# A change to a kernel

A Trainium2 kernel in Tile for eight cores. Each change is traced through the code before it is run; then its result is given, and at the end why.

## The inputs

From the reference program:

~~~python
D_MODEL = 1024
BATCH = 1
SEQ = 1024
DEPTH = 1
GRID_W = 64
D_MIX = D_MODEL
GDN_WIDTH = D_MIX // 2
NA_WIDTH = D_MIX - GDN_WIDTH
GDN_HEAD_DIM = 128
GDN_HEADS = GDN_WIDTH // GDN_HEAD_DIM
NA_HEAD_DIM = 64
NA_HEADS = NA_WIDTH // NA_HEAD_DIM
CONV_WIDTH = 5
GDN_CHUNK = 64
GDN_CONV_CH = 3 * GDN_WIDTH
NA_WIN_R = 8
NA_WIN_C = 16
NA_QBLK_C = 16
NA_KSPAN_C = NA_QBLK_C + NA_WIN_C
D_FF = 4 * D_MODEL
DEEPNORM_ALPHA = (2 * DEPTH) ** 0.25
DEEPNORM_BETA = (8 * DEPTH) ** -0.25
LN_EPS = 1e-5
RMS_EPS = 1e-6
SPLIT_POINTS = (3 * GDN_WIDTH, 4 * GDN_WIDTH, 4 * GDN_WIDTH + 2 * GDN_HEADS, 4 * GDN_WIDTH + 4 * GDN_HEADS)
D_IN = 4 * GDN_WIDTH + 4 * GDN_HEADS + 3 * NA_WIDTH
kernel_name = "hybrid_gdn_natten_deepnorm_encoder"
_first_inputs = setup_float32
_narrow_inputs = setup_float32
~~~

## The kernel

This version passes the check below. Parts that the changes do not touch are left out, as marked.

~~~python
import math
from contextlib import ExitStack
import ml_dtypes
import numpy as np
import concourse.bass as bass
from concourse import mybir
from concourse import replica_groups as rgp
F32 = mybir.dt.float32
BF = mybir.dt.bfloat16
ACT = mybir.ActivationFunctionType
ALU = mybir.AluOpType
AX = mybir.AxisListType
PSUM = bass.MemoryType.PSUM
T = 1024
D = 1024
NT = 8
ALPHA = 2 ** 0.25
LN_EPS = 1e-5
RMS_EPS = 1e-6
NEGBIG = -1e30
PAD = 160
RL1 = 2 * PAD + 465
SPANS = (0, 8, 24, 32)
def input_shard_spec():
    return {}
def _na_valid(own_reversed):
    t = np.arange(T)
    act = T - 1 - t if own_reversed else t
    r, c = act // 64, act % 64
    r0 = np.clip(r - 4, 0, 8)
    c0 = np.clip(c - 8, 0, 48)
    rv = (r[None, :] >= r0[:, None]) & (r[None, :] < r0[:, None] + 8)
    cv = (c[None, :] >= c0[:, None]) & (c[None, :] < c0[:, None] + 16)
    return rv & cv
def _na_masks():
    out = np.zeros((2, 128, 3, 384), np.float32)
    for d in range(2):
        v = _na_valid(bool(d))
        for ti, j in enumerate((0, 1, 3)):
            q = np.arange(8)[:, None] * 64 + 16 * j + np.arange(16)[None, :]
            k = np.arange(12)[:, None] * 64 + SPANS[j] + np.arange(32)[None, :]
            m = v[q.reshape(-1)][:, k.reshape(-1)]
            assert (m.sum(1) == 128).all()
            out[d, :, ti, :] = np.where(m, 0.0, NEGBIG)[::-1]
    return out.reshape(2, 128, 3 * 384)
NROW = 50
def _consts():
# ... lines 48 to 67 left out
    for d in range(2):
        for r in range(15):
            rp[d, r, (r // 5) * 5 + 4 - r % 5 if d == 1 else r] = 1.0
    bf = ml_dtypes.bfloat16
    return cb.astype(bf), cf.astype(np.float32), perm.astype(bf), rp.astype(bf)
def kernel(tc, ins, outs):
    with ExitStack() as st:
        _body(tc, ins, outs, st)
def _body(tc, ins, outs, st):
    nc = tc.nc
    pe, act, dve, pool, sp = nc.tensor, nc.scalar, nc.vector, nc.gpsimd, nc.sync
    GROUPS = [list(range(8))]
# ... lines 80 to 85 left out
    NCB = cb.shape[1]
    ET = mybir.EngineType
# ... lines 88 to 91 left out
    def pl(name, side, bufs=1, stack=None, **kw):
        return (stack or st).enter_context(tc.tile_pool(name=name, bufs=bufs, side=side, **kw))
    ps = st.enter_context(tc.tile_pool(name="ps", bufs=1, space=PSUM))
    P1 = pl("persist", "left")
    WB = pl("wbuf", "left", bufs=3)
    projst, mixst, lnst = ExitStack(), ExitStack(), ExitStack()
    EA = pl("early", "left", stack=projst)
    MB = pl("mixb", "right", stack=mixst)
    LN = pl("lnin", "right", stack=lnst)
    TAGS = {"A": 2, "G": 4, "N": 1, "O": 1}
    def bank(name, dt=F32, tag="A"):
        return ps.tile([128, 512 if dt == F32 else 1024], dt, name=name, tag=tag, bufs=TAGS[tag])
    def v3(ap, c=128):
        return ap.rearrange("p (a c) -> p a c", c=c)
    def v2(ap):
        return ap.rearrange("p a c -> p (a c)")
    def bc(ap, n=128):
        return ap.unsqueeze(2).to_broadcast([128, ap.shape[1], n])
    x = ins["x"][0]
    w_in = ins["w_in"][0]
    cbt = P1.tile([128, NCB], BF, name="cbt")
# ... lines 113 to 116 left out
    cft = P1.tile([128, 512], F32, name="cft")
    tri, sl, ones_f, flip_f = [cft[:, 128 * i:128 * i + 128] for i in range(4)]
    pm = P1.tile([128, 128], BF, name="pm")
    rowsA = P1.tile([16, 128], BF, name="rowsA")
    rowsC = P1.tile([15, 128], BF, name="rowsC")
    rows = P1.tile([NROW, 128], BF, name="rows")
    perm_rows = P1.tile([15, 15], BF, name="perm_rows")
    al2 = P1.tile([128, 16], BF, name="al2")
    WQ, WK, WV, WNQ, WNK, WNV, WAB = [128 * i for i in range(7)]
    wraw = EA.tile([128, 8, 784], BF, name="wraw")
    spq = [None]
    in_manual = [False]
    def after(ins, other):
        tc.add_manual_dep(ins.ins, other.ins.name, mybir.DependencyInfo(mybir.DependencyClass.Sync, mybir.DependencyReason.DATA), reason="order of loads")
    def spd(out, in_):
        if spq[0] is None or in_manual[0]:
            spq[0] = sp.dma_start(out=out, in_=in_)
        else:
            with tc.issue_after(spq[0].ins):
                spq[0] = sp.dma_start(out=out, in_=in_)
        return spq[0]
    def wcol(dst, off, width=128):
        spd(wraw[:, :, dst:dst + width], w_in[:, bass.ds(off, width)].rearrange("(k p) f -> p k f", p=128))
    wz = EA.tile([128, 8, 512], BF, name="wz")
    xt = [LN.tile([128, D], BF, name=f"xt{i}") for i in range(6)]
    rps = LN.tile([1, 4 * RL1], BF, name="rps")
    bias = MB.tile([128, 6, 384], BF, name="bias")
    bmask = EA.tile([128, 3, 384], BF, name="bmask")
    strip = nc.dram_tensor("rp_strip", [2 * RL1], BF)
    dj = nc.dram_tensor("rp_cols", [2, 3, 16, 19, 32], BF)
    Zt = [[MB.tile([128, 4, 128], BF, name=f"Z{n}_{h}") for h in range(2)] for n in range(1, 7)]
    wlt = [[MB.tile([128, 4, 128], BF, name=f"wl{n}_{h}") for h in range(2)] for n in range(1, 7)]
    eye4 = eye.unsqueeze(1).to_broadcast([128, 4, 128])
    def const(name, v):
        t = P1.tile([128, 1], F32, name=name)
        dve.memset(t[:], v)
        return t
    def x_load(i):
        spd(xt[i][:], x[bass.ds(dr * ((7 - 2 * i) * 128) + i * 128, 128), :])
# ... lines 156 to 179 left out
    def vec_dmas():
        for s in (1, 2, 0):
            pool.dma_start(out=rowsC[5 * s:5 * s + 5, :], in_=ins["conv_w"][0, :, bass.ds(hd * 128 + s * 512, 128)])
        pool.dma_start(out=perm_rows[:], in_=h_rp[bass.ds(dr, 1)].rearrange("a p f -> (a p) f"))
        src = ins["rpb"].rearrange("l h r c -> l h (r c)")[0, bass.ds(hd * 2, 2), :]
        pool.dma_start(out=v3(rps[:], RL1)[:, 0:2, PAD:PAD + 465], in_=src.unsqueeze(0))
        pool.dma_start(out=rows[0:1, :], in_=ins["gdn_norm_g"][:, :])
    def vec_dmas2():
        pool.dma_start(out=rows[1:33, :], in_=ins["b1"][0].rearrange("(k p) -> k p", p=128))
        pool.dma_start(out=rows[33:34, 0:64], in_=ins["na_norm_g"][:, :])
        pool.dma_start(out=rows[33:34, 64:128], in_=ins["na_norm_g"][:, :])
        pool.dma_start(out=rows[34:42, :], in_=ins["ln1_g"][0].rearrange("(k p) -> k p", p=128))
        pool.dma_start(out=rows[42:50, :], in_=ins["ln1_b"][0].rearrange("(k p) -> k p", p=128))
    def flip_rpb():
        r4 = v3(rps[:], RL1)
        pool.tensor_copy(out=r4[:, 2:4, PAD:PAD + 465], in_=r4[:, 0:2, PAD:PAD + 465][:, :, ::-1])
        spd(strip[:].unsqueeze(0), rps[0:1, bass.ds(dr * 2 * RL1, 2 * RL1)])
    def dj_dmas():
        a0 = strip[:]
        for h in range(2):
            for ti, sh in enumerate((0, 8, 16)):
                spd(dj[h, ti], bass.AP(a0.tensor, h * RL1 + PAD - sh, [[1, 16], [31, 19], [1, 32]]))
    bias_last = []
    def bias_dmas():
        dj0 = dj[:]
        for h in range(2):
            for ti in range(3):
                bias_last.append(spd(bias[:, h * 3 + ti, :], bass.AP(dj0.tensor, (h * 3 + ti) * 16 * 608, [[32, 8], [608, 16], [1, 384]])))
    def part(ap, n, odd):
        return ap.rearrange("p i (m two b) -> p i m two b", two=2, b=1 << n)[:, :, :, odd, :]
    def zinit():
        for n in range(1, 7):
            for h in range(2):
                pool.tensor_copy(out=part(Zt[n - 1][h][:], n, 1), in_=part(eye4, n, 1))
    def wlinit():
        for n in range(1, 7):
            for h in range(2):
                pool.memset(part(wlt[n - 1][h][:], n, 0), 0.0)
    cols = P1.tile([128, 65], F32, name="cols")
    colsb = P1.tile([128, 15], BF, name="colsb")
    cols1a = P1.tile([128, 16], F32, name="cols1a")
    dg = EA.tile([128, 15, 128], BF, name="dg")
    def taps():
        pcols = bank("pcols", tag="N")
        pe.matmul(pcols[:, 0:15], lhsT=rowsC[:], rhs=perm_rows[:], start=True, stop=True)
        dve.tensor_copy(out=colsb[:], in_=pcols[:, 0:15])
        for s in (1, 2, 0):
            pool.tensor_tensor(out=dg[:, 5 * s:5 * s + 5, :], in0=eye.unsqueeze(1).to_broadcast([128, 5, 128]),
                               in1=colsb[:, 5 * s:5 * s + 5].unsqueeze(2).to_broadcast([128, 5, 128]), op=ALU.mult)
    def other_cols():
        pcols = bank("pcols2", tag="N")
        pe.matmul(pcols[:, 0:NROW], lhsT=rows[:], rhs=eye[0:NROW, 0:NROW], start=True, stop=True)
        dve.tensor_copy(out=cols[:, 15:65], in_=pcols[:, 0:NROW])
        dve.tensor_scalar(out=cols1a[:], in0=cols[:, 49:65], scalar1=ALPHA, scalar2=None, op0=ALU.mult)
    colsA = P1.tile([128, 16], F32, name="colsA")
    xT = EA.tile([128, 8, 768], BF, name="xT")
    mvs, rss, pts = {}, {}, {}
    def ln_stats(i):
        mv = LN.tile([128, 2], F32, name=f"mv{i}")
        bs = LN.tile([128, 2, 6], F32, name=f"bs{i}")
        rs = LN.tile([128, 1], F32, name=f"rs{i}")
# ... lines 241 to 243 left out
        if i == 5:
            rv = LN.tile([128, 1], F32, name="rv5")
            dve.tensor_scalar(out=rv[:], in0=mv[:, 1:2], scalar1=LN_EPS, scalar2=None, op0=ALU.add)
            pool.tensor_tensor(out=rs[:], in0=rv[:], in1=mhalf[:], op=ALU.pow)
            mvs[i], rss[i] = mv, rs
# ... lines 249 to 252 left out
    def ln_stats_act(i):
        mv = LN.tile([128, 2], F32, name=f"mv{i}")
        rs = LN.tile([128, 1], F32, name=f"rs{i}")
        jk = LN.tile([128, D], BF, name="jk", tag="jk", bufs=1)
        act.activation(out=jk[:], in_=xt[i][:], func=ACT.Copy, scale=-1.0 / D, accum_out=mv[:, 0:1])
        act.activation(out=jk[:], in_=xt[i][:], func=ACT.Square, bias=mv[:, 0:1], accum_out=mv[:, 1:2])
        act.activation(out=rs[:], in_=mv[:, 1:2], func=ACT.Ln, scale=1.0 / D, bias=epsln[:])
        act.activation(out=rs[:], in_=rs[:], func=ACT.Exp, scale=-0.5)
        mvs[i], rss[i] = mv, rs
        negated.add(i)
    negated = set()
    def ln_apply_a(i):
        xn = LN.tile([128, D], BF, name="xn", tag="xn", bufs=4)
        dve.tensor_scalar(out=xn[:], in0=xt[i][:], scalar1=mvs[i][:, 0:1], scalar2=rss[i][:], op0=ALU.add if i in negated else ALU.subtract, op1=ALU.mult)
        xns[i] = xn
    xns = {}
    def ln_apply(i):
        ln_apply_a(i)
        ln_apply_t(i)
    def ln_apply_t(i):
        xn = xns[i]
        gp, a = i // 4, i % 4
        if a == 0:
            pts[gp] = [bank(f"pt{gp}{m}", BF, tag=tg) for m, tg in enumerate("GGGG" if gp == 0 else "AA")]
        w = 512 if gp == 0 else 256
        per = 2 if gp == 0 else 4
        for k in range(8):
            o = (k % per) * w + a * 128
            pe.transpose(pts[gp][k // per][:, o:o + 128], xn[:, k * 128:(k + 1) * 128], pm[:])
    def ln_evac(gp, k, on_act):
        w = 512 if gp == 0 else 256
        per = 2 if gp == 0 else 4
        src = pts[gp][k // per][:, (k % per) * w:(k % per) * w + w]
        o = xT[:, k, gp * 512:gp * 512 + w]
        if on_act:
            act.activation(out=o, in_=src, func=ACT.Identity, scale=colsA[:, k:k + 1], bias=colsA[:, 8 + k:9 + k])
        else:
            dve.tensor_scalar(out=o, in0=src, scalar1=colsA[:, k:k + 1], scalar2=colsA[:, 8 + k:9 + k], op0=ALU.mult, op1=ALU.add)
    def proj(off, lo, n, tag="A"):
        p = bank("pj", tag=tag)
        for m, k in enumerate((0, 2, 1, 4, 3, 5, 6, 7)):
            pe.matmul(p[:, 0:n], lhsT=wraw[:, k, off:off + 128], rhs=xT[:, k, lo:lo + n], start=(m == 0), stop=(m == 7))
        return p
    hx = [EA.tile([128, 516], BF, name=f"hx{s}") for s in range(3)]
    own = [MB.tile([128, 512], BF, name=f"own{s}") for s in range(3)]
    snd = [MB.tile([128, 512], BF, name=f"snd{s}") for s in range(3)]
    rcv = [MB.tile([128, 512], BF, name=f"rcv{s}") for s in range(3)]
    abx = P1.tile([128, 4, 16], F32, name="abx")
    ext = P1.tile([128, 4, 16], F32, name="ext")
    gbt = P1.tile([128, 4, 16], F32, name="gbt")
    nea = P1.tile([128, 8], F32, name="nea")
    gbo = P1.tile([128, 2, 4], F32, name="gbo")
    absel = P1.tile([128, 4, 2], F32, name="absel")
    absnd = P1.tile([128, 4, 2], F32, name="absnd")
    abrcv = P1.tile([128, 4, 2], F32, name="abrcv")
    SEC = (WQ, WK, WV)
    def ab_prep():
        act.activation(out=nea[:], in_=al2[:, 0:8], func=ACT.Exp)
    def ab_proj():
        p = bank("pab", tag="O")
        for i in range(4):
            for k in range(8):
                pe.matmul(p[:, i * 16:(i + 1) * 16], lhsT=xT[:, k, i * 128:(i + 1) * 128], rhs=wraw[:, k, WAB:WAB + 16], start=(k == 0), stop=(k == 7))
        pab = v3(p[:, 0:64], 16)
        dve.tensor_tensor(out=abx[:, :, 0:8], in0=pab[:, :, 0:8], in1=al2[:, 8:16].unsqueeze(1).to_broadcast([128, 4, 8]), op=ALU.add)
        dve.tensor_scalar(out=ext[:, :, 8:16], in0=pab[:, :, 8:16], scalar1=-1.0, scalar2=80.0, op0=ALU.mult, op1=ALU.min)
        dve.scalar_tensor_tensor(out=ext[:, :, 0:8], in0=abx[:, :, 0:8], scalar=-1.0, in1=abx[:, :, 0:8], op0=ALU.mult, op1=ALU.min)
    def ab_act():
        act.activation(out=ext[:], in_=ext[:], func=ACT.Exp)
        act.activation(out=abx[:, :, 8:16], in_=ext[:, :, 0:8], func=ACT.Ln, bias=1.0)
    def ab_fin():
        dve.tensor_scalar(out=gbt[:, :, 8:16], in0=ext[:, :, 8:16], scalar1=1.0, scalar2=None, op0=ALU.add)
        dve.reciprocal(out=gbt[:, :, 8:16], in_=gbt[:, :, 8:16])
        dve.scalar_tensor_tensor(out=gbt[:, :, 0:8], in0=abx[:, :, 0:8], scalar=0.0, in1=abx[:, :, 8:16], op0=ALU.max, op1=ALU.add)
        dve.scalar_tensor_tensor(out=gbt[:, :, 0:8], in0=gbt[:, :, 0:8], scalar=-1.0, in1=nea[:].unsqueeze(1).to_broadcast([128, 4, 8]), op0=ALU.mult, op1=ALU.mult)
        peer = hd + 4 - dr * 4
        for e in range(2):
            dve.tensor_copy(out=absel[:, :, e:e + 1], in_=gbt[:, :, bass.ds(peer + 8 * e, 1)])
        for e in range(2):
            dve.tensor_copy(out=gbo[:, e, :], in_=gbt[:, :, bass.ds(pid + 8 * e, 1)].rearrange("p a b -> p (a b)"))
    def ab_flip():
        p = bank("pabf", tag="O")
        pe.matmul(p[:, 0:8], lhsT=flip_f, rhs=absel[:].rearrange("p a b -> p (a b)"), start=True, stop=True)
        dve.tensor_copy(out=absnd[:], in_=v3(p[:, 0:8], 2)[:, ::-1, :])
    def section_proj(s):
        p = proj(SEC[s], 0, 512, tag="G")
        if s == 1:
            dve.tensor_copy(out=hx[s][:, 2:514], in_=p[:])
        else:
            act.copy(out=hx[s][:, 2:514], in_=p[:])
    xh2 = EA.tile([128, 8, 2], BF, name="xh2")
    def halo_x():
        for m in range(2):
            o = xh2[:, 4 * m:4 * m + 4, :]
            g_, b_ = [colsA[:, c + 4 * m:c + 4 * m + 4].unsqueeze(2).to_broadcast([128, 4, 2]) for c in (0, 8)]
            t = EA.tile([128, 4, 2], F32, name=f"xh2f{m}")
            dve.tensor_tensor(out=t[:], in0=v3(pts[1][m][:], 256)[:, :, 0:2], in1=g_, op=ALU.mult)
            dve.tensor_tensor(out=o, in0=t[:], in1=b_, op=ALU.add)
    def halos():
        p = bank("phalo", tag="N")
        for s in (1, 2, 0):
            for k in range(8):
                pe.matmul(p[:, 2 * s:2 * s + 2], lhsT=wraw[:, k, SEC[s]:SEC[s] + 128], rhs=xh2[:, k, :], start=(k == 0), stop=(k == 7))
        for s in (1, 2, 0):
            dve.tensor_copy(out=hx[s][:, 514:516], in_=p[:, 2 * s:2 * s + 2])
    silu = {}
    def section_conv(s):
        p = bank("pconv", tag="G")
        for tap in range(5):
            pe.matmul(p[:], lhsT=dg[:, 5 * s + tap, :], rhs=hx[s][:, tap:tap + 512], start=(tap == 0), stop=(tap == 4))
        act.activation(out=own[s][:], in_=p[:], func=ACT.Silu)
        silu[s] = dve.tensor_copy(out=snd[s][:], in_=own[s][:, ::-1])
    GBL = {}
    def sm(name, n=4, dt=F32):
        return P1.tile([128, n], dt, name=name)
    bet, exs, ngc, Es, egs = {}, {}, {}, {}, {}
    gtm = [[MB.tile([128, 4, 128], BF, name=f"gt{h}{m}", tag=f"gt{m}", bufs=1) for m in range(2)] for h in range(2)]
    def gates0(h, g, beta):
        ghb, glo = sm(f"ghb{h}", 4, BF), sm(f"glo{h}")
        first = dve.tensor_copy(out=ghb[:], in_=g)
        dve.tensor_tensor(out=glo[:], in0=g, in1=ghb[:], op=ALU.subtract)
        for i in range(4):
            dve.tensor_scalar(out=gtm[h][0][:, i, :], in0=tri_b, scalar1=g[:, i:i + 1], scalar2=None, op0=ALU.mult)
        for i in range(4):
            dve.tensor_scalar(out=gtm[h][1][:, i, :], in0=tri_b, scalar1=glo[:, i:i + 1], scalar2=None, op0=ALU.mult)
        bet[h] = beta
        return first
    def gates1(h, g):
# ... lines 381 to 385 left out
        E_, eg = MB.tile([128, 4, 128], BF, name=f"E{h}"), MB.tile([128, 4, 128], BF, name=f"eg{h}")
# ... lines 387 to 389 left out
        pe.matmul(p[:], lhsT=sl_b, rhs=gl, start=False, stop=False)
        pe.matmul(v3(p[:]), lhsT=eye, rhs=neg.unsqueeze(1).to_broadcast([128, 4, 128]), start=False, stop=True)
        act.activation(out=ex[:], in_=pgc[:, 0:12], func=ACT.Exp)
        act.activation(out=v2(E_[:]), in_=p[:], func=ACT.Exp)
# ... lines 394 to 400 left out
    OWN = P1.tile([128, 8, 128], BF, name="OWN")
    xaT = P1.tile([128, 8, 128], BF, name="xaT")
    zs = P1.tile([128, 512], BF, name="zs")
    def own_tokens():
        own_tile = nc.s_assert_within(hd + dr * (3 - hd * 2), 0, 3)
        pool.tensor_copy(out=OWN[:], in_=xT[:].rearrange("p k (a c) -> p k a c", c=128)[:, :, bass.ds(own_tile, 1), :].rearrange("p k a c -> p k (a c)"))
    zc = P1.tile([128, 512], F32, name="zc")
    ze = P1.tile([128, 512], F32, name="ze")
    def gate_mm():
        pz = bank("pz", tag="G")
        for e in range(4):
            for k in range(8):
                pe.matmul(pz[:, e * 128:(e + 1) * 128], lhsT=wz[:, k, e * 128:(e + 1) * 128], rhs=OWN[:, k, :], start=(k == 0), stop=(k == 7))
        act.copy(out=zc[:], in_=pz[:])
        pool.tensor_scalar(out=ze[:], in0=zc[:], scalar1=-80.0, scalar2=None, op0=ALU.max)
    def gate_act(m):
        if m == 0:
            act.activation(out=ze[:], in_=ze[:], func=ACT.Exp, scale=-1.0)
        elif m == 1:
            act.activation(out=ze[:], in_=ze[:], func=ACT.Ln, bias=1.0)
        else:
            act.activation(out=ze[:], in_=ze[:], func=ACT.Exp, scale=-1.0)
    def ch(s, n):
        return own[s][:, n * 128:(n + 1) * 128] if n < 4 else rcv[s][:, (n - 4) * 128:(n - 3) * 128]
    def hs_(s, h):
        return own[s][:] if h == 0 else rcv[s][:]
    ss = P1.tile([128, 16], F32, name="ss")
    bp, kds, rinv = sm("bp", 8), sm("kds", 8), sm("rinv", 8)
    rk = sm("rk", 8)
    sqs = {}
    def sumsq_a(s, h):
        sq = sqs[s, h] = MB.tile([128, 512], BF, name="sq", tag="sq", bufs=2)
        dve.tensor_tensor(out=sq[:], in0=hs_(s, h), in1=hs_(s, h), op=ALU.mult)
    def sumsq_b(s, h, col):
        sq = sqs[s, h]
        p = bank("pss", tag="N")
        for i in range(4):
            pe.matmul(p[:, i:i + 1], lhsT=sq[:, i * 128:(i + 1) * 128], rhs=ones_b[:, 0:1], start=True, stop=True)
        dve.tensor_scalar(out=ss[:, col:col + 4], in0=p[:, 0:4], scalar1=RMS_EPS if s == 1 else 0.0, scalar2=None, op0=ALU.add)
    def sumsq(s, h, col):
        sumsq_a(s, h)
        sumsq_b(s, h, col)
    pkk = {}
    def start_a(h):
        c4 = slice(4 * h, 4 * h + 4)
        dve.reciprocal(out=bp[:, c4], in_=ss[:, c4])
        dve.tensor_tensor(out=bp[:, c4], in0=bp[:, c4], in1=bet[h], op=ALU.mult)
    def start_kk(h):
        p = pkk[h] = bank("pkk", tag="G")
        for i in range(4):
            pe.matmul(p[:, i * 128:(i + 1) * 128], lhsT=ch(1, 4 * h + i), rhs=ch(1, 4 * h + i), start=True, stop=True)
    vT = MB.tile([128, 12, 64], BF, name="vT")
    def na_v():
        p = proj(WNV, 0, 512, tag="G")
        act.copy(out=v2(vT[:, 0:8, :]), in_=p[:])
    epsln = const("epsln", LN_EPS)
    epso = const("epso", 128.0 * RMS_EPS * RMS_EPS)
# ... lines 458 to 472 left out
        def warm(n):
            for _ in range(n):
                pe.matmul(dummy[:], lhsT=eye, rhs=cbt[:, 0:512], start=True, stop=True)
# ... lines 476 to 518 left out
    def peer_of(arm, rank):
        src = rgp.logical_to_physical_core_id(arm.logical)
        dst = rgp.logical_to_physical_core_id(arm.logical - arm.logical % 8 + rank)
        return rgp.CoreAddress.from_physical(dst), rgp.get_dma_mask_from_physical(src, dst)
    with tc.collective(replica_groups=GROUPS, shared_outs=[abrcv[:]] + [r_[:] for r_ in rcv], sems=4, stream="pair", alternate_barrier_sems=True) as cc:
        cnt = None
        for arm in tc.SwitchCoreId([ET.Pool], n=128):
# ... lines 526 to 528 left out
            kw = dict(pid=to.pnc, routing_id=to.rid, dma_engine_mask=mask)
            cc.remote_dma(abrcv[:], absnd[:], remote_sem=cc.sems[3], **kw)
            for s in (1, 2, 0):
                cc.remote_dma(rcv[s][:], snd[s][:], remote_sem=cc.sems[s], **kw)
        cc.wait_inc(cc.sems[3], cnt, acquire=[abrcv[:]])
        for s in (1, 2, 0):
            cc.wait_inc(cc.sems[s], cnt, acquire=[rcv[s][:]])
    rcvd = P1.tile([128, 1], BF, name="rcvd")
    wout = P1.tile([128, 8, 1024], BF, name="wout")
# ... lines 538 to 540 left out
    def load_w(P, which, c):
        if which == 1:
            t = P.tile([128, 8, 512], BF, name=f"w1c{c}", tag="wc")
            spd(t[:], w1v[:, :, c * 512:(c + 1) * 512])
            w1c.append(t)
        else:
            t = P.tile([128, 4, 1024], BF, name=f"w2c{c}", tag="wc")
            spd(t[:], w2v[:, 4 * c:4 * c + 4, :])
            w2c.append(t)
# ... lines 550 to 564 left out
    GB = pl("gdn", "right", stack=mixst, reuse_waits="tile")
    def t1k(name, **kw):
        return GB.tile([128, 4, 128], BF, name=name, **kw)
    def lev(n):
        return lvm[:, n * 128:(n + 1) * 128].unsqueeze(1).to_broadcast([128, 4, 128])
    def pp(ap, n):
        return ap.rearrange("p (i m b) -> p i m b", i=4, b=1 << n)
    wt = [t1k(f"wt{h}") for h in range(2)]
    X = [t1k(f"X{h}") for h in range(2)]
    XT = [t1k(f"XT{h}") for h in range(2)]
# ... lines 575 to 578 left out
    MT = [t1k(f"MT{h}") for h in range(2)]
    QP = [t1k(f"QP{h}") for h in range(2)]
    r = [GB.tile([128, 4, 256], BF, name=f"r{h}") for h in range(2)]
    uw = [GB.tile([128, 4, 256], BF, name=f"uw{h}") for h in range(2)]
    def start_wt(h):
        p = pkk[h]
        for i in range(4):
            dve.scalar_tensor_tensor(out=wt[h][:, i, :], in0=p[:, i * 128:(i + 1) * 128], scalar=bp[:, 4 * h + i:4 * h + i + 1],
                                     in1=Es[h][:, i, :], op0=ALU.mult, op1=ALU.mult)
        dve.tensor_tensor(out=XT[h][:], in0=wt[h][:], in1=lev(0), op=ALU.mult)
        dve.tensor_tensor(out=XT[h][:], in0=XT[h][:], in1=eye4, op=ALU.add)
        for n in range(1, 7):
            e = dve if n in (1, 2) else pool
            e.tensor_tensor(out=part(wlt[n - 1][h][:], n, 1), in0=part(wt[h][:], n, 1), in1=part(lev(n), n, 1), op=ALU.mult)
    def start_x(h):
        p = bank("pxt", BF, tag="G")
        for i in range(4):
            pe.transpose(p[:, i * 128:(i + 1) * 128], XT[h][:, i, :], eye)
        act.copy(out=X[h][:], in_=v3(p[:, 0:512]))
    def lz(n, h):
        Z = Zt[n - 1][h]
        p = bank("pZ", tag="G")
        pe.matmul(pp(p[:, 0:256], n), lhsT=eye, rhs=part(eye4, n, 0), start=True, stop=False)
        for i in range(4):
            pe.matmul(p[:, i * 64:(i + 1) * 64].rearrange("p (m b) -> p m b", b=1 << n), lhsT=wlt[n - 1][h][:, i, :], rhs=part(X[h][:], n, 0)[:, i], start=False, stop=(i == 3))
        act.copy(out=part(Z[:], n, 0), in_=pp(p[:, 0:256], n))
    def lx(n, h):
        Z = Zt[n - 1][h]
        if n < 6:
            px = bank("pX", tag="G")
            for i in range(4):
                pe.matmul(px[:, i * 64:(i + 1) * 64].rearrange("p (m b) -> p m b", b=1 << n), lhsT=XT[h][:, i, :], rhs=part(Z[:], n, 0)[:, i], start=True, stop=True)
            dve.tensor_copy(out=part(X[h][:], n, 0), in_=pp(px[:, 0:256], n))
        p = bank("pXT", tag="G")
        for i in range(4):
            pe.matmul(p[:, i * 64:(i + 1) * 64].rearrange("p (m b) -> p m b", b=1 << n), lhsT=Z[:, i, :], rhs=part(XT[h][:], n, 1)[:, i], start=True, stop=True)
        act.copy(out=part(XT[h][:], n, 1), in_=pp(p[:, 0:256], n))
    def keys(h):
        c4 = slice(4 * h, 4 * h + 4)
        dve.tensor_tensor(out=kds[:, c4], in0=bp[:, c4], in1=exs[h][:, 4:8], op=ALU.mult)
        act.activation(out=rk[:, c4], in_=ss[:, c4], func=ACT.Ln)
        act.activation(out=rinv[:, c4], in_=rk[:, c4], func=ACT.Exp, scale=0.5)
        p = bank("pkt", BF)
        p2 = bank("pvt", BF)
        for i in range(4):
            pe.transpose(p[:, i * 128:(i + 1) * 128], ch(1, 4 * h + i), eye)
        for i in range(4):
            pe.transpose(p2[:, i * 128:(i + 1) * 128], ch(2, 4 * h + i), eye)
        dve.tensor_tensor(out=r[h][:, :, 128:256], in0=v3(p[:, 0:512]), in1=bc(ngc[h][:]), op=ALU.mult)
        for i in range(4):
            act.activation(out=r[h][:, i, 0:128], in_=p2[:, i * 128:(i + 1) * 128], func=ACT.Copy, scale=rinv[:, 4 * h + i:4 * h + i + 1])
        dve.tensor_tensor(out=kd[h][:], in0=v3(p[:, 0:512]), in1=bc(kds[:, c4]), op=ALU.mult)
    def queries(h):
        p = bank("pkq", tag="G")
        for i in range(4):
            pe.matmul(p[:, i * 128:(i + 1) * 128], lhsT=ch(1, 4 * h + i), rhs=ch(0, 4 * h + i), start=True, stop=True)
        for i in range(4):
            dve.scalar_tensor_tensor(out=pq[h][:, i, :], in0=p[:, i * 128:(i + 1) * 128], scalar=bp[:, 4 * h + i:4 * h + i + 1],
                                     in1=Es[h][:, i, :], op0=ALU.mult, op1=ALU.mult)
        pool.tensor_tensor(out=v2(qd[h][:]), in0=hs_(0, h), in1=v2(egs[h][:]), op=ALU.mult)
        pool.tensor_tensor(out=igl[h][:], in0=eye4, in1=bc(exs[h][:, 8:12]), op=ALU.mult)
    def fin_uw(h):
        for i2 in range(2):
            p = bank("puw", tag="G")
            for a in range(2):
                i = 2 * i2 + a
                pe.matmul(p[:, a * 256:(a + 1) * 256], lhsT=XT[h][:, i, :], rhs=r[h][:, i, :], start=True, stop=True)
            o = uw[h][:, 2 * i2:2 * i2 + 2, :]
            act.copy(out=o, in_=v3(p[:], 256))
    def fin_mq(h):
        p = bank("pM", tag="G")
        for i in range(4):
            pe.matmul(p[:, i * 128:(i + 1) * 128], lhsT=uw[h][:, i, 128:256], rhs=kd[h][:, i, :], start=True, stop=True)
        dve.tensor_tensor(out=MT[h][:], in0=v3(p[:]), in1=igl[h][:], op=ALU.add)
        p = bank("pQ", tag="G")
        for i in range(4):
            pe.matmul(p[:, i * 128:(i + 1) * 128], lhsT=uw[h][:, i, 128:256], rhs=pq[h][:, i, :], start=True, stop=True)
        dve.tensor_tensor(out=QP[h][:], in0=v3(p[:]), in1=qd[h][:], op=ALU.add)
    SGW = 132
    cmb = GB.tile([128, 8, SGW + 128], BF, name="cmb")
    sg = cmb[:, :, 0:SGW]
    nas = cmb[:, :, SGW:SGW + 128]
    def slot(n):
        return bass.ds(dr * (7 - 2 * n) + n, 1)
    scan = {"S": None}
    def scan_chunk(n):
        h, i = n // 4, n % 4
        if i == 0:
            scan["b"] = [bank("pSa", tag="G"), bank("pSb", tag="G")], [bank("poa", tag="G"), bank("pob", tag="G")]
        pS, pO = scan["b"]
        c = slice((i // 2) * 128, (i // 2) * 128 + 128)
        pSn, pon = pS[i % 2], pO[i % 2]
        S = scan["S"]
        if n < NT - 1:
            pe.matmul(pSn[:, c], lhsT=kd[h][:, i, :], rhs=uw[h][:, i, 0:128], start=True, stop=(n == 0))
            if n > 0:
                pe.matmul(pSn[:, c], lhsT=MT[h][:, i, :], rhs=S[:], start=False, stop=True)
        pe.matmul(pon[:, c], lhsT=uw[h][:, i, 0:128], rhs=pq[h][:, i, :], start=True, stop=(n == 0))
        if n > 0:
            pe.matmul(pon[:, c], lhsT=S[:], rhs=QP[h][:, i, :], start=False, stop=True)
        if n < NT - 1:
            S = GB.tile([128, 128], BF, name="S", tag="S", bufs=3)
            act.copy(out=S[:], in_=pSn[:, c])
            scan["S"] = S
        o = sg[:, slot(n), 0:128].rearrange("p a c -> p (a c)")
        dve.tensor_copy(out=o if n < 4 else o[:, ::-1], in_=pon[:, c])
    nq = MB.tile([128, 4, 128], BF, name="nq")
    nk = MB.tile([128, 12, 64], BF, name="nk")
    vblk = MB.tile([128, 3, 4, 128], BF, name="vblk")
    vx = MB.tile([128, 12, 256], BF, name="vx")
    ona = GB.tile([128, 512], BF, name="ona")
    onav = v3(ona[:], 64)
    def na_bias():
        for h in range(2):
            for ti in range(3):
                pool.tensor_tensor(out=bias[:, 3 * h + ti, :], in0=bias[:, 3 * h + ti, :], in1=bmask[:, ti, :], op=ALU.add)
    def na_k():
        p = proj(WNK, 0, 512, tag="G")
        act.copy(out=v2(nk[:, 0:8, :]), in_=p[:])
    def na_q():
        p = proj(WNQ, 0, 512)
        act.activation(out=nq[:].rearrange("p j (r c) -> p r j c", c=16), in_=p[:].rearrange("p (r j c) -> p r j c", j=4, c=16), func=ACT.Copy, scale=0.125)
    def na_k2():
        p = proj(WNK, 512, 256)
        act.copy(out=v2(nk[:, 8:12, :]), in_=p[:, 0:256])
    def na_v2():
        p = proj(WNV, 512, 256)
        act.copy(out=v2(vT[:, 8:12, :]), in_=p[:, 0:256])
    def na_vblk():
        for j in range(4):
            pool.tensor_copy(out=vblk[:, :, j, :].rearrange("p b (r c) -> p b r c", c=32),
                            in_=vT[:, :, SPANS[j]:SPANS[j] + 32].rearrange("p (b r) c -> p b r c", r=4))
    def na_vx():
        pool.memset(vx[:, :, 64:192], 1.0)
        for b0, nb in ((0, 8), (8, 4)):
            p = bank("pvx", BF)
            for b in range(nb):
                pe.transpose(p[:, b * 128:(b + 1) * 128], vblk[:, (b0 + b) // 4, (b0 + b) % 4, :], eye)
            pv = v3(p[:, 0:nb * 128])
            cp = act.copy
            cp(out=vx[:, b0:b0 + nb, 0:64], in_=pv[:, :, 0:64])
            cp(out=vx[:, b0:b0 + nb, 192:256], in_=pv[:, :, 64:128])
    po_ = {}
    prs, prts = {}, {}
    def na_sc(s):
        h, j = s // 4, s % 4
        hp = slice(64 * h, 64 * h + 64)
        p = bank("psc", tag="A")
        ti = (0, 1, 1, 2)[j]
        pe.matmul(p[:, 0:384], lhsT=flip, rhs=bias[:, h * 3 + ti, :], start=True, stop=False)
        pe.matmul(p[:, 0:384], lhsT=nq[hp, j, :], rhs=nk[hp, :, SPANS[j]:SPANS[j] + 32], start=False, stop=True)
        nm = GB.tile([128, 1], F32, name="nm", tag="nm", bufs=4)
        dve.tensor_reduce(out=nm[:], in_=p[:, 0:384], axis=AX.X, op=ALU.max, negate=True)
        pr = prs[s] = GB.tile([128, 384], BF, name="pr", tag="pr", bufs=2)
        act.activation(out=pr[:], in_=p[:, 0:384], func=ACT.Exp, bias=nm[:])
    def na_tr(s):
        pr = prs[s]
        pt = bank("ppt", BF, tag="N")
        for b in range(3):
            pe.transpose(pt[:, b * 128:(b + 1) * 128], pr[:, b * 128:(b + 1) * 128], eye)
        prt = prts[s] = GB.tile([128, 384], BF, name="prt", tag="prt", bufs=4)
        dve.tensor_copy(out=prt[:], in_=pt[:, 0:384])
    def na_pv(s):
        h, j = s // 4, s % 4
        if j == 0:
            po_[h] = bank("pno", tag="O")
        po, prt = po_[h], prts[s]
        for b in range(3):
            pe.matmul(po[:, j * 128:(j + 1) * 128], lhsT=vx[:, b * 4 + j, 128 * h:128 * h + 128], rhs=prt[:, b * 128:(b + 1) * 128], start=(b == 0), stop=(b == 2))
    def na_step(s):
        if s < 8:
            na_sc(s)
        if 0 <= s - 1 < 8:
            na_tr(s - 1)
        for d in {2: (0,), 3: (1,), 4: (2,), 5: (3,), 8: (4, 5), 9: (6,), 10: (7,)}.get(s, ()):
            na_pv(d)
    lnn = {}
    def na_norm_a(h, c0, c1):
        po = po_[h]
        sqn = GB.tile([128, 512], BF, name="sqn", tag="sqn", bufs=1)
        act.activation(out=sqn[:, c0:c1], in_=po[:, c0:c1], func=ACT.Square)
        lnn[h, c0] = sqn
    def na_norm_b(h, c0, c1):
        hp = slice(64 * h, 64 * h + 64)
        sqn = lnn[h, c0]
        pn = bank("pns", tag="N")
        pe.matmul(pn[:, c0:c1], lhsT=nwt[:, 128 * h:128 * h + 128], rhs=sqn[:, c0:c1], start=True, stop=True)
        if c0 == 0:
            lnn[h] = GB.tile([128, 512], F32, name="ln_", tag="ln_", bufs=1)
        ln_ = lnn[h]
        act.activation(out=ln_[hp, c0:c1], in_=pn[hp, c0:c1], func=ACT.Ln)
        act.activation(out=ln_[hp, c0:c1], in_=ln_[hp, c0:c1], func=ACT.Exp, scale=-0.5)
    def na_norm_c(h):
        hp = slice(64 * h, 64 * h + 64)
        pv, lv = [t[hp, :].rearrange("p (j r c) -> p r j c", j=4, c=16) for t in (po_[h], lnn[h])]
        for e in range(2):
            o = nas[hp, 0:4, 64 * e:64 * e + 64].rearrange("p a (j c) -> p a j c", c=16)
            dve.tensor_tensor(out=o, in0=pv[:, e::2], in1=lv[:, e::2], op=ALU.mult)
    def na_mirror():
        dve.tensor_copy(out=nas[:, 4:8, :], in_=nas[:, 0:4, :][:, ::-1, :])
    if True:
        start_wt(0)
        start_x(0)
        start_wt(1)
        na_v()
        arrived = dve.tensor_copy(out=rcvd[:], in_=rcv[0][:, 0:1])
        spd(wout[:], ins["w_out"][0].rearrange("(k p) f -> p k f", p=128))
        after(spq[0], arrived)
        for c in range(3):
            load_w(WB, 1, c)
        lz(1, 0)
        start_x(1)
        na_k()
        for k in range(4):
            ln_evac(1, k, False)
            ln_evac(1, 4 + k, True)
        lx(1, 0)
        na_q()
        lz(1, 1)
        sumsq_a(0, 0)
        na_v2()
        lx(1, 1)
        na_vblk()
        lz(2, 0)
        na_k2()
        sumsq_b(0, 0, 8)
        lz(2, 1)
        lx(2, 0)
        keys(0)
        lx(2, 1)
        sumsq_a(0, 1)
        lz(3, 0)
        na_vx()
        sumsq_b(0, 1, 12)
        pool.memset(sg[:, :, 128:SGW], 0.0)
        for n in range(NT):
            pool.tensor_copy(out=sg[:, slot(n), 128:129].rearrange("p a c -> p (a c)"), in_=ss[:, 8 + n:9 + n])
        other_cols()
        na_bias()
    projst.close()
    WB2 = pl("wbuf2", "left", bufs=5, reuse_waits="tile")
    if True:
        for c in range(3, 8):
            load_w(WB2, 1, c)
        lz(3, 1)
        lx(3, 0)
        keys(1)
        lx(3, 1)
        lz(4, 0)
        queries(0)
        na_step(0)
        lz(4, 1)
        lx(4, 0)
        na_step(1)
        lx(4, 1)
        lz(5, 0)
        queries(1)
        na_step(2)
        lz(5, 1)
        lx(5, 0)
        na_step(3)
        lx(5, 1)
        lz(6, 0)
        gate_act(0)
        na_step(4)
        lz(6, 1)
        lx(6, 0)
        gate_act(1)
        fin_uw(0)
        na_step(5)
        lx(6, 1)
        gate_act(2)
        fin_mq(0)
        fin_uw(1)
        na_step(6)
        dve.scalar_tensor_tensor(out=zs[:], in0=zc[:], scalar=cols[:, 15:16], in1=ze[:], op0=ALU.mult, op1=ALU.mult)
        na_norm_a(0, 0, 512)
        scan_chunk(0)
        fin_mq(1)
        scan_chunk(1)
        na_norm_b(0, 0, 512)
        na_step(7)
        scan_chunk(2)
        na_norm_c(0)
        scan_chunk(3)
        na_step(8)
        scan_chunk(4)
        na_step(9)
        na_step(10)
        na_norm_a(1, 0, 512)
        scan_chunk(5)
        na_norm_b(1, 0, 512)
        scan_chunk(6)
        na_norm_c(1)
        na_mirror()
        scan_chunk(7)
    reg.close()
    in_manual[0] = False
    def a2a(dst, src):
        with tc.collective(replica_groups=GROUPS, shared_outs=[dst[:]], sems=1) as cc:
            (recv,) = cc.sems
            inc = cc.remote_dma_broadcast_einops(dst[:], src[:], remote_sem=recv, rearrange="R P S F -> S P R F")
            cc.wait_inc(recv, inc, acquire=[dst[:]])
    rall = P1.tile([128, 8, SGW + 128], BF, name="rall")
    rg = rall[:, :, 0:SGW]
    rna = rall[:, :, SGW:SGW + 128]
    a2a(rall, cmb)
    dve.tensor_scalar(out=xaT[:], in0=OWN[:], scalar1=ALPHA, scalar2=None, op0=ALU.mult)
    ont = P1.tile([128, 4, 128], BF, name="ont")
    got = dve.tensor_scalar(out=ont[:], in0=rna[:, bass.ds(dr * 4, 4), :], scalar1=cols[:, 48:49], scalar2=None, op0=ALU.mult)
    mixst.close()
    LB = pl("late", "right", reuse_waits="tile")
    WB3 = pl("wbuf3", "right", bufs=5, reuse_waits="tile")
    g2b = LB.tile([128, D], BF, name="g2b")
    b2b = LB.tile([128, D], BF, name="b2b")
    b2r = LB.tile([1, D], BF, name="b2r")
    for c in range(5):
        load_w(WB3, 2, c)
        if c == 0:
            after(spq[0], got)
    spd(g2b[:], ins["ln2_g"][0].partition_broadcast(128))
    spd(b2b[:], ins["ln2_b"][0].partition_broadcast(128))
    spd(b2r[:], ins["b2"][:, :])
    for c in range(5, 8):
        load_w(WB, 2, c)
    def warm_after(n, ins):
        with tc.issue_after(ins.ins):
            d = bank("warm", tag="A")
            for _ in range(n):
                pe.matmul(d[:], lhsT=eye, rhs=cbt[:, 0:512], start=True, stop=True)
    osum = LB.tile([128, 512], BF, name="osum")
    dve.tensor_tensor(out=v3(osum[:]), in0=rg[:, 0:4, 0:128], in1=rg[:, 4:8, 0:128], op=ALU.add)
    osq = LB.tile([128, 512], BF, name="osq")
    act.activation(out=osq[:], in_=osum[:], func=ACT.Square)
    ssc = LB.tile([128, 4], BF, name="ssc")
    dve.tensor_scalar(out=ssc[:], in0=rg[:, 0:4, 128:129].rearrange("p a c -> p (a c)"), scalar1=128.0 * RMS_EPS, scalar2=None, op0=ALU.mult)
    p = bank("pos")
    for i in range(4):
        pe.matmul(p[:, i * 128:(i + 1) * 128], lhsT=ssc[:, i:i + 1].to_broadcast([128, 128]), rhs=eye, start=(i == 0), stop=False)
    pe.matmul(p[:], lhsT=mean_b, rhs=osq[:], start=False, stop=True)
    orn = LB.tile([128, 512], BF, name="orn")
    oln = LB.tile([128, 512], F32, name="oln")
    act.activation(out=oln[:], in_=p[:], func=ACT.Ln, bias=epso[:])
    act.activation(out=orn[:], in_=oln[:], func=ACT.Exp, scale=-0.5)
    ozg = LB.tile([128, 512], BF, name="ozg")
    dve.tensor_tensor(out=ozg[:], in0=osum[:], in1=zs[:], op=ALU.mult)
    og = LB.tile([128, 512], BF, name="og")
    dve.tensor_tensor(out=og[:], in0=ozg[:], in1=orn[:], op=ALU.mult)
    pm1 = [bank("pm1a", tag="O"), bank("pm1b", tag="N")]
    for hf in range(2):
        for kk in range(4):
            pe.matmul(pm1[hf][:, kk * 128:(kk + 1) * 128], lhsT=xaT[:, 4 * hf + kk, :], rhs=eye, start=(kk == 0), stop=False)
    for hf in range(2):
        for m in range(4):
            pe.matmul(pm1[hf][:], lhsT=ont[:, m, :], rhs=wout[:, 4 + m, hf * 512:(hf + 1) * 512], start=False, stop=False)
    for hf in range(2):
        for m in range(4):
            pe.matmul(pm1[hf][:], lhsT=og[:, m * 128:(m + 1) * 128], rhs=wout[:, m, hf * 512:(hf + 1) * 512], start=False, stop=(m == 3))
    def norm_stats(banks, nm):
        bs = LB.tile([128, 2, 6], F32, name=f"bs{nm}")
        mv = LB.tile([128, 2], F32, name=f"mv{nm}")
        rs = LB.tile([128, 1], F32, name=f"rs{nm}")
        for hf in range(2):
            dve.bn_stats(out=bs[:, hf, :], in_=banks[hf][:])
        dve.bn_aggr(out=mv[:], in_=bs[:])
        act.activation(out=rs[:], in_=mv[:, 1:2], func=ACT.Ln, bias=epsln[:])
        act.activation(out=rs[:], in_=rs[:], func=ACT.Exp, scale=-0.5)
        return mv, rs
    mv1, rs1 = norm_stats(pm1, "1")
    xh = LB.tile([128, D], BF, name="xh")
    nmr = LB.tile([128, 1], F32, name="nmr")
    dve.tensor_scalar(out=nmr[:], in0=mv1[:, 0:1], scalar1=rs1[:], scalar2=-1.0, op0=ALU.mult, op1=ALU.mult)
    dve.tensor_scalar(out=xh[:, 0:512], in0=pm1[0][:], scalar1=mv1[:, 0:1], scalar2=rs1[:], op0=ALU.subtract, op1=ALU.mult)
    act.activation(out=xh[:, 512:1024], in_=pm1[1][:], func=ACT.Identity, scale=rs1[:], bias=nmr[:])
    x1T = LB.tile([128, 8, 128], BF, name="x1T")
    x1a = LB.tile([128, 8, 128], BF, name="x1a")
    px = [bank("px1", BF), bank("px2", BF)]
    for k in (0, 4, 1, 5, 2, 6, 3, 7):
        pe.transpose(px[k // 4][:, (k % 4) * 128:(k % 4) * 128 + 128], xh[:, k * 128:(k + 1) * 128], pm[:])
    for k in (0, 4, 1, 5, 2, 6, 3, 7):
        src = px[k // 4][:, (k % 4) * 128:(k % 4) * 128 + 128]
        if k >= 4:
            act.activation(out=x1T[:, k, :], in_=src, func=ACT.Identity, scale=cols[:, 49 + k:50 + k], bias=cols[:, 57 + k:58 + k])
        else:
            dve.tensor_scalar(out=x1T[:, k, :], in0=src, scalar1=cols[:, 49 + k:50 + k], scalar2=cols[:, 57 + k:58 + k], op0=ALU.mult, op1=ALU.add)
    dve.tensor_scalar(out=x1a[:], in0=x1T[:], scalar1=ALPHA, scalar2=None, op0=ALU.mult)
    hT = LB.tile([128, 32, 128], BF, name="hT")
    for c in range(8):
        p = bank("pf1", tag="G")
        rl = LB.tile([128, 512], F32, name="rl", tag="rl", bufs=3)
        for f in range(4):
            for k in range(8):
                pe.matmul(p[:, f * 128:(f + 1) * 128], lhsT=w1c[c][:, k, f * 128:(f + 1) * 128], rhs=x1T[:, k, :], start=(k == 0), stop=(k == 7))
        for f in range(4):
            fs = slice(f * 128, (f + 1) * 128)
            act.activation(out=rl[:, fs], in_=p[:, fs], func=ACT.Relu, bias=cols[:, 16 + 4 * c + f:17 + 4 * c + f])
        dve.tensor_tensor(out=hT[:, 4 * c:4 * c + 4, :].rearrange("p a c -> p (a c)"), in0=rl[:], in1=rl[:], op=ALU.mult)
    pm2 = [bank("pm2a", tag="O"), bank("pm2b", tag="N")]
    for hf in range(2):
        pe.matmul(pm2[hf][:], lhsT=ones_b[0:1, :], rhs=b2r[0:1, hf * 512:(hf + 1) * 512], start=True, stop=False)
        for kk in range(4):
            pe.matmul(pm2[hf][:, kk * 128:(kk + 1) * 128], lhsT=x1a[:, 4 * hf + kk, :], rhs=eye, start=False, stop=False)
    for hf in range(2):
        for f in range(32):
            pe.matmul(pm2[hf][:], lhsT=hT[:, f, :], rhs=w2c[f // 4][:, f % 4, hf * 512:(hf + 1) * 512], start=False, stop=(f == 31))
    mv2, rs2 = norm_stats(pm2, "2")
    yt = LB.tile([128, 512], F32, name="yt")
    yb = LB.tile([128, 512], BF, name="yb")
    fin = LB.tile([128, D], BF, name="fin")
    nm2 = LB.tile([128, 1], F32, name="nm2")
    dve.scalar_tensor_tensor(out=yt[:], in0=pm2[0][:], scalar=mv2[:, 0:1], in1=g2b[:, 0:512], op0=ALU.subtract, op1=ALU.mult)
    dve.tensor_scalar(out=nm2[:], in0=mv2[:, 0:1], scalar1=rs2[:], scalar2=-1.0, op0=ALU.mult, op1=ALU.mult)
    act.activation(out=yb[:], in_=pm2[1][:], func=ACT.Identity, scale=rs2[:], bias=nm2[:])
    dve.scalar_tensor_tensor(out=fin[:, 0:512], in0=yt[:], scalar=rs2[:], in1=b2b[:, 0:512], op0=ALU.mult, op1=ALU.add)
    dve.tensor_tensor(out=yb[:], in0=yb[:], in1=g2b[:, 512:1024], op=ALU.mult)
    dve.tensor_tensor(out=fin[:, 512:1024], in0=yb[:], in1=b2b[:, 512:1024], op=ALU.add)
    al = LB.tile([128, 8, D], BF, name="al")
    with tc.If(pid == 0):
        sp.dma_start(out=outs[0][0, 0:128, :], in_=fin[:])
    with tc.collective(replica_groups=GROUPS, shared_outs=[al[:]], sems=2, stream="gather", alternate_barrier_sems=True) as cc:
        cnts = {}
        for arm in tc.SwitchCoreId([ET.Pool], n=128):
            me = arm.logical % 8
            if me == 0:
                cc.wait_entry_barrier(synchronizes=[])
                continue
            to, mask = peer_of(arm, 0)
            assert cnts.setdefault(me, bin(mask).count("1")) == bin(mask).count("1")
            for hf in range(2):
                hs = slice(hf * 512, (hf + 1) * 512)
                cc.remote_dma(al[:, me, hs], fin[:, hs], remote_sem=cc.sems[hf], pid=to.pnc, routing_id=to.rid, dma_engine_mask=mask)
        with tc.If(pid == 0):
            for hf in range(2):
                hs = slice(hf * 512, (hf + 1) * 512)
                cc.wait_inc(cc.sems[hf], sum(cnts.values()), acquire=[al[:, 1:8, hs]])
    with tc.If(pid == 0):
        o = outs[0][0].rearrange("(r p) f -> p r f", p=128)
        for hf in range(2):
            hs = slice(hf * 512, (hf + 1) * 512)
            sp.dma_start(out=o[:, 1:8, hs], in_=al[:, 1:8, hs])
~~~

## The check

Each version is built for the chip and then run in the instruction-level simulator with its race detector on. The run must end, and the outputs must be finite and agree with the reference within bounds. A version can fail by a data race, a semaphore race, a deadlock, NaN or inf, wrong values, a read of memory that it has not written, or a refusal by the build. The simulator fills memory that was never written with NaN and refuses most reads of bytes that still belong to an earlier tile. Tile gives a tile its slot at its first write; tiles of one tag take their slots in the order in which the code first writes them, while other ready work may be reordered; a deadlock over slots is found when the kernel is built.

## Change 1, to the kernel above

~~~diff
--- before.py
+++ after.py
@@ -639,18 +639,18 @@
         pool.tensor_tensor(out=igl[h][:], in0=eye4, in1=bc(exs[h][:, 8:12]), op=ALU.mult)
     def fin_uw(h):
         for i2 in range(2):
-            p = bank("puw", tag="G")
+            p = bank("puw", tag="GA"[h])
             for a in range(2):
                 i = 2 * i2 + a
                 pe.matmul(p[:, a * 256:(a + 1) * 256], lhsT=XT[h][:, i, :], rhs=r[h][:, i, :], start=True, stop=True)
             o = uw[h][:, 2 * i2:2 * i2 + 2, :]
-            act.copy(out=o, in_=v3(p[:], 256))
+            (act.copy if i2 == 0 else dve.tensor_copy)(out=o, in_=v3(p[:], 256))
     def fin_mq(h):
-        p = bank("pM", tag="G")
+        p = bank("pM", tag="GA"[h])
         for i in range(4):
             pe.matmul(p[:, i * 128:(i + 1) * 128], lhsT=uw[h][:, i, 128:256], rhs=kd[h][:, i, :], start=True, stop=True)
         dve.tensor_tensor(out=MT[h][:], in0=v3(p[:]), in1=igl[h][:], op=ALU.add)
-        p = bank("pQ", tag="G")
+        p = bank("pQ", tag="GA"[h])
         for i in range(4):
             pe.matmul(p[:, i * 128:(i + 1) * 128], lhsT=uw[h][:, i, 128:256], rhs=pq[h][:, i, :], start=True, stop=True)
         dve.tensor_tensor(out=QP[h][:], in0=v3(p[:]), in1=qd[h][:], op=ALU.add)
@@ -792,13 +792,17 @@
         for k in range(4):
             ln_evac(1, k, False)
             ln_evac(1, 4 + k, True)
+        gate_act(0)
         lx(1, 0)
+        gate_act(1)
         na_q()
+        gate_act(2)
         lz(1, 1)
         sumsq_a(0, 0)
         na_v2()
         lx(1, 1)
         na_vblk()
+        dve.scalar_tensor_tensor(out=zs[:], in0=zc[:], scalar=cols[:, 15:16], in1=ze[:], op0=ALU.mult, op1=ALU.mult)
         lz(2, 0)
         na_k2()
         sumsq_b(0, 0, 8)
@@ -839,39 +843,35 @@
         na_step(3)
         lx(5, 1)
         lz(6, 0)
-        gate_act(0)
         na_step(4)
         lz(6, 1)
         lx(6, 0)
-        gate_act(1)
         fin_uw(0)
         na_step(5)
         lx(6, 1)
-        gate_act(2)
         fin_mq(0)
+        scan_chunk(0)
         fin_uw(1)
         na_step(6)
-        dve.scalar_tensor_tensor(out=zs[:], in0=zc[:], scalar=cols[:, 15:16], in1=ze[:], op0=ALU.mult, op1=ALU.mult)
+        scan_chunk(1)
+        fin_mq(1)
         na_norm_a(0, 0, 512)
-        scan_chunk(0)
-        fin_mq(1)
-        scan_chunk(1)
+        scan_chunk(2)
         na_norm_b(0, 0, 512)
+        scan_chunk(3)
         na_step(7)
-        scan_chunk(2)
         na_norm_c(0)
-        scan_chunk(3)
+        scan_chunk(4)
         na_step(8)
-        scan_chunk(4)
+        scan_chunk(5)
         na_step(9)
         na_step(10)
         na_norm_a(1, 0, 512)
-        scan_chunk(5)
+        scan_chunk(6)
         na_norm_b(1, 0, 512)
-        scan_chunk(6)
+        scan_chunk(7)
         na_norm_c(1)
         na_mirror()
-        scan_chunk(7)
     reg.close()
     in_manual[0] = False
     def a2a(dst, src):
@@ -885,6 +885,8 @@
     a2a(rall, cmb)
     dve.tensor_scalar(out=xaT[:], in0=OWN[:], scalar1=ALPHA, scalar2=None, op0=ALU.mult)
     ont = P1.tile([128, 4, 128], BF, name="ont")
+    osum = P1.tile([128, 512], BF, name="osum")
+    dve.tensor_tensor(out=v3(osum[:]), in0=rg[:, 0:4, 0:128], in1=rg[:, 4:8, 0:128], op=ALU.add)
     got = dve.tensor_scalar(out=ont[:], in0=rna[:, bass.ds(dr * 4, 4), :], scalar1=cols[:, 48:49], scalar2=None, op0=ALU.mult)
     mixst.close()
     LB = pl("late", "right", reuse_waits="tile")
@@ -906,8 +908,6 @@
             d = bank("warm", tag="A")
             for _ in range(n):
                 pe.matmul(d[:], lhsT=eye, rhs=cbt[:, 0:512], start=True, stop=True)
-    osum = LB.tile([128, 512], BF, name="osum")
-    dve.tensor_tensor(out=v3(osum[:]), in0=rg[:, 0:4, 0:128], in1=rg[:, 4:8, 0:128], op=ALU.add)
     osq = LB.tile([128, 512], BF, name="osq")
     act.activation(out=osq[:], in_=osum[:], func=ACT.Square)
     ssc = LB.tile([128, 4], BF, name="ssc")
@@ -995,7 +995,7 @@
     al = LB.tile([128, 8, D], BF, name="al")
     with tc.If(pid == 0):
         sp.dma_start(out=outs[0][0, 0:128, :], in_=fin[:])
-    with tc.collective(replica_groups=GROUPS, shared_outs=[al[:]], sems=2, stream="gather", alternate_barrier_sems=True) as cc:
+    with tc.collective(replica_groups=GROUPS, shared_outs=[al[:]], sems=4, stream="gather", alternate_barrier_sems=True) as cc:
         cnts = {}
         for arm in tc.SwitchCoreId([ET.Pool], n=128):
             me = arm.logical % 8
@@ -1004,15 +1004,15 @@
                 continue
             to, mask = peer_of(arm, 0)
             assert cnts.setdefault(me, bin(mask).count("1")) == bin(mask).count("1")
-            for hf in range(2):
-                hs = slice(hf * 512, (hf + 1) * 512)
+            for hf in range(4):
+                hs = slice(hf * 256, (hf + 1) * 256)
                 cc.remote_dma(al[:, me, hs], fin[:, hs], remote_sem=cc.sems[hf], pid=to.pnc, routing_id=to.rid, dma_engine_mask=mask)
         with tc.If(pid == 0):
-            for hf in range(2):
-                hs = slice(hf * 512, (hf + 1) * 512)
+            for hf in range(4):
+                hs = slice(hf * 256, (hf + 1) * 256)
                 cc.wait_inc(cc.sems[hf], sum(cnts.values()), acquire=[al[:, 1:8, hs]])
     with tc.If(pid == 0):
         o = outs[0][0].rearrange("(r p) f -> p r f", p=128)
-        for hf in range(2):
-            hs = slice(hf * 512, (hf + 1) * 512)
+        for hf in range(4):
+            hs = slice(hf * 256, (hf + 1) * 256)
             sp.dma_start(out=o[:, 1:8, hs], in_=al[:, 1:8, hs])
~~~

### Trace

1. Hunks in order.
 - `fin_uw`/`fin_mq`: banks `puw`, `pM`, `pQ` move from tag "G" (4 slots) to `"GA"[h]`, so h=1 uses "A" (2 slots). The second half of `uw` is evacuated by the vector engine.
 - Middle block: `gate_act(0..2)` is hoisted to the area around `lx(1, 0)`/`na_q()`. The `zs` instruction is hoisted to after `na_vblk()`; it touches `zc`, `ze`, `cols[:, 15:16]` and `zs`.
 - Late block: those four calls are removed from their old places, and the `scan_chunk` calls are moved earlier among `fin_*` and `na_*`.
 - `osum`: moves from pool `LB` to `P1`, and its add is traced before `got`.
 - Gather: `sems=2` becomes 4, and the column slices go from 512 to 256 in the send, wait and store loops.

2. Bank tags in `fin_uw`/`fin_mq`. `"GA"[0]` is "G" and `"GA"[1]` is "A", both keys of `TAGS`. For h=1 the code writes `puw`, `puw`, then `psc` from `na_step(6)`, then `pM`, `pQ`, then `psc` from `na_step(7)`, all on the two "A" slots. Each `puw` is released by its copy into `uw[1]`. `psc` is released by `tensor_reduce` and the Exp. `pM` and `pQ` are released by their adds. Does any of those releases need a later "A" tile? The copy into `uw` reads only its bank. The Exp writes `pr`, which has 2 slots and is freed by the transposes of `na_tr`, which use tag "N". No cycle appears on "A".

3. The new evacuation `(act.copy if i2 == 0 else dve.tensor_copy)(out=o, in_=v3(p[:], 256))` reads float32 PSUM and writes bf16 SBUF. The Trainium skill's PSUM page lets the vector engine read PSUM. `p` is a separate tile for each `i2`, so the two engines read different banks. `o` covers `[:, 0:2]` and then `[:, 2:4]`, which are disjoint. This is legal.

4. Scan order and the four "G" slots. `scan_chunk(0)` names `pSa, pSb, poa, pob`. First writes are pSa and poa in chunk 0, then pSb and pob in chunk 1. The tiles hold all four "G" slots until chunk 3.
 - Earlier "G" users are `pZ`/`pXT` of level 6, `puw` of `fin_uw(0)`, and `pM`/`pQ` of `fin_mq(0)`. All are written before chunk 0 and freed by their own evacuations.
 - What "G" tile comes between chunks 0 and 3? `fin_uw(1)` and `fin_mq(1)` do, and they are now on "A". The `na_*` calls use A, N and O. So no "G" request waits on a bank that chunks 1 to 3 still hold.
 - Under the old tags `fin_uw(1)` after chunk 0 would have taken "G", so the retag matches the move.

5. Data for the scan.
 - Chunk 0 (h=0, i=0) reads `kd[0]`, `uw[0]`, `pq[0]`, written by `keys(0)`, `fin_uw(0)`, `queries(0)`, all before it.
 - Chunk 1 adds `MT[0]` and `QP[0]` from `fin_mq(0)`, which precedes it.
 - Chunk 4 (h=1, i=0) opens a second set of four banks and reads `uw[1]`, `MT[1]`, `QP[1]`. `fin_uw(1)` and `fin_mq(1)` stand before `scan_chunk(2)`.
 - The second `pSa` and `poa` take their slots after the copies of chunks 0 and 2, and the other two likewise after chunks 1 and 3; all are traced earlier.
 - Chunk 7 has `n < NT - 1` false, so it writes only `pob`. `S` rotates over 3 slots, with one read in the next chunk.
 The reorder closes.

6. `gate_act(0..2)`, hoisted. Each works in place on `ze`: Exp(-z), Ln(1+·), Exp(-·), in order on one tile. `ze` is written by `gate_mm`, whose call is not in the printed lines. It reads `wz` from pool `EA`, closed at `projst.close()`, so a call belongs before that point; its exact place is left out. No printed line contradicts it.

7. The hoisted line `dve.scalar_tensor_tensor(out=zs[:], in0=zc[:], scalar=cols[:, 15:16], in1=ze[:], ...)`. Who writes `cols[:, 15:16]` before it?
 - `cols = P1.tile([128, 65], F32, name="cols")` writes nothing.
 - The only printed write is in `other_cols`: `dve.tensor_copy(out=cols[:, 15:65], in_=pcols[:, 0:NROW])`. Column 15 there is row 0 of `rows`, loaded by `pool.dma_start(out=rows[0:1, :], in_=ins["gdn_norm_g"][:, :])`.
 - `taps()` writes `colsb`, a different tile. `colsA` and `cols1a` are different tiles as well.

8. Where does `other_cols()` run? The printed call is the line after the `sg` copies: `other_cols()` then `na_bias()`, just before `projst.close()`. The order is now `lx(1, 1)`, `na_vblk()`, the `zs` instruction, `lz(2, 0)`, `na_k2()`, `sumsq_b(0, 0, 8)`, ..., `na_vx()`, `sumsq_b(0, 1, 12)`, the `sg` loop, `other_cols()`. The read is traced many instructions ahead of the write. In the previous version the `zs` line stood after `na_step(6)`, well past `other_cols()`.

9. Could reordering save it? Dependencies are tracked from the access history in trace order. At the `zs` read no write of `cols` exists, so no read-after-write edge can be made. The later `tensor_copy` gets a write-after-read edge on column 15 and is forced behind the `zs` read. Both are also on the vector engine. So on every schedule `zs` reads column 15 before its bytes are written.

10. Could an unseen line write it? Lines 476 to 518 and others are left out. An extra `other_cols()` call there would duplicate the printed one, and nothing printed suggests it. The printed text has one call and one writer. The fault stands on that: bytes of a tile that nothing has written, and `cols` has not even had the first write that gives it a slot.

11. `osum` in `P1`: 512 bf16, 1 KiB per partition. The add reads `rg`, a view of `rall`, after `a2a(rall, cmb)` and its `wait_inc(..., acquire=[dst[:]])`. Later readers `osq` and `ozg` use the same name, and the old `LB` allocation is gone. Growth is small and the total cannot be formed.

12. Gather. `hf` 0..3 gives slices 0:256, 256:512, 512:768, 768:1024, covering D=1024. Each sender uses `cc.sems[hf]` with four semaphores allocated. Each wait takes `sum(cnts.values())` on its own semaphore; `cnts` records the per-sender mask count, unchanged per DMA. Each store reads `al[:, 1:8, hs]`, acquired by the matching wait. Rows 1 to 7 are filled by the seven senders. This closes.

13. Weighing: the tag moves, the scan order, `osum` and the four-way gather hold. The hoist of `zs` over `other_cols()` puts a read of `cols[:, 15:16]` ahead of its only printed write, certain on any schedule. The forecast is a refused read of never-written memory. NaN flowing through `zs` into `ozg` would be the later consequence.

Verdict before the run: it reads memory that it has not written, or goes out of bounds (chance of passing: 4 in 100).

### Result

The version read memory that it had not written, or went out of bounds.

~~~text
concourse.bass_interp.WorkerFailure: Worker process crashed during simulation: 1 (exit code 1), 2 (exit code 1), 3 (exit code 1), 4 (exit code 1), 5 (exit code 1), 6 (exit code 1), 7 (exit code 1), 8 (exit code 1)
Worker 1 raised RuntimeError: Attempt to read data for sbuf tensor cols_163 (id: 49) accessed memory that's uninitialized
(The other workers' errors are in this exception's `raised`, and on stderr.)
~~~

## Trying a fix

Steps 7 to 9 of the trace already found this fault. The `cols_163` of worker 1's message is the tile `cols`, read at column 15 by the hoisted `zs` line, ahead of the write to `cols[:, 15:65]` in `other_cols()`. A repair must trace that read after that write.

~~~diff
--- before.py
+++ after.py
@@ -803,5 +803,4 @@
         lx(1, 1)
         na_vblk()
-        dve.scalar_tensor_tensor(out=zs[:], in0=zc[:], scalar=cols[:, 15:16], in1=ze[:], op0=ALU.mult, op1=ALU.mult)
         lz(2, 0)
         na_k2()
@@ -819,4 +818,5 @@
             pool.tensor_copy(out=sg[:, slot(n), 128:129].rearrange("p a c -> p (a c)"), in_=ss[:, 8 + n:9 + n])
         other_cols()
+        dve.scalar_tensor_tensor(out=zs[:], in0=zc[:], scalar=cols[:, 15:16], in1=ze[:], op0=ALU.mult, op1=ALU.mult)
         na_bias()
     projst.close()
~~~

Traced directly after `other_cols()`, the `zs` line gets a dependency on the copy that fills column 15, and the three `gate_act` calls still precede it. Its four tiles belong to `P1`, so neither slots nor space change. The build had already completed. What remains is a fault that the early stop hid, in the hoisted gate, the new scan order or the four-way gather. The printed code shows none, so a pass is expected. Chance of passing: 88 in 100.

The patched version was refused by the build.

~~~text
(TensorCopy: I-1947)Source Kernel "test_kernel:timed_kernel"File "kernel.py",line 684 [INTERNAL_ERROR] [NCC_IBIR158] Access pattern out of bounds on instruction 'I-1947'. Pattern: [[2080,128],[-1,128]] - Please open a support ticket at https:/issues/new. You may also be able to obtain more information using the 'XLA_IR_DEBUG' and 'XLA_HLO_DEBUG' environment variables.
~~~

### A second try, on top of the first

The run shows another fault, and says nothing for or against the first cause: the message is about a copy at line 684, not `cols`. Counted from the hunk headers, line 684 is the `dve.tensor_copy` that ends `scan_chunk`. Its output row is 8 * (132 + 128) = 2080 elements, and `[-1,128]` is `o[:, ::-1]`, taken for n from 4 to 7. The start comes from `slot(n)` and holds `dr`, so it is likely in a register; from a static start under 127, a step of -1 leaves the tensor. The true addresses, 260 * slot + 127 down to 260 * slot, are inside. Change 1 moved these calls; why the same line passed before is not visible. The repair reverses the PSUM source instead, whose start is static. No other printed reversal has a `dr` offset.

~~~diff
--- before.py
+++ after.py
@@ -682,5 +682,5 @@
             scan["S"] = S
         o = sg[:, slot(n), 0:128].rearrange("p a c -> p (a c)")
-        dve.tensor_copy(out=o if n < 4 else o[:, ::-1], in_=pon[:, c])
+        dve.tensor_copy(out=o, in_=pon[:, c] if n < 4 else pon[:, c][:, ::-1])
     nq = MB.tile([128, 4, 128], BF, name="nq")
     nk = MB.tile([128, 12, 64], BF, name="nk")
~~~

Reversing the source stores the same 128 values in the same places. The output then has the ascending form that chunks 0 to 3 use. The source starts at column 127 or 255 of its bank and runs down inside the tile, with no register. Slots, dependencies and space stay as they are. The main risk is that the refusal has a cause in the register arithmetic that this form shares, or that the simulator finds something that the build hid. Chance of passing: 80 in 100.

The patched version passed the check.

The pass bears out both patches together. The last two versions differ only in the scan copy, so its reversed output was what the build refused; the register as reason stays a guess, since the definition of `dr` is left out. The first try said that the build had already completed. Change 1 did reach the simulator with this same copy, but that stop did not show that the build would accept the copy once the `zs` line was moved. The patched version was not run on a chip. Both patches cure, and keep the early `gate_act` calls. Given up is the place of `zs` before `lz(2, 0)`; moving `other_cols()` up was untried.

## Why change 1 failed

Tile makes a read wait only for writes traced before it, and a later write is ordered behind that read. This rule comes from the tracking of dependencies in trace order, and the message bears it out. Before the change, the `zs` line stood after `na_step(6)`, past `other_cols()`.

The second point comes from the build: it refused an output with a descending step although, by the code, the addresses are in range at run time. That is not a rule against every such output, since the kernel before the change has the same line and passed. The last run changed only which side of the copy is reversed, and it was accepted. What made the build treat `o[:, ::-1]` differently from the kernel before the change, or why the refusal appeared only after the move of `zs`, is not shown.

A chip would be harmed by the first fault as well: by the code, `zs` would be scaled by whatever bytes were in SBUF instead of `gdn_norm_g`, and `zs` feeds `ozg` and the output. This was not run on a chip.

The trace in hindsight. The forecast before the run was right, and by the true cause: steps 7 to 9 decided it. The message settles the doubt of step 10 about a second `other_cols()` call in left-out lines.

Step 4 is inexact in "The tiles hold all four "G" slots until chunk 3": all four are held only from chunk 1 to the copies of chunk 2, because pSa and poa are last used in chunk 2, while pSb and pob are used again in chunk 3. The conclusion there is unaffected.

Step 5 is false in "with one read in the next chunk": chunks 1 to 6 each read the previous `S` twice, in the matmuls into `pSn` and `pon`, and only chunk 7 reads it once. All those reads stand in the next chunk, so the rotation over 3 slots still holds.

Step 6 rested on the left-out `gate_mm()` call; the patched version keeps the three early `gate_act` calls and passes. Step 12's cover of 1024 columns by four slices of 256 recounts correctly, and the patched version keeps it as well. The trace did not examine the reversed output of the scan copy, which the build refused after the first try. The order of the scan calls that step 5 closed is the one that passed.

To carry over. When an instruction is hoisted in a Tile kernel, find for every operand, per-partition scalars included, the call that first writes those columns, and check that this call is still traced before the new place. Where the build refuses a copy whose reversed output starts at a run-time offset, reversing the side whose start is static stores the same values and is worth trying.
